# Closing section of the merged-output projection: last weight half, residual add, and the squares and transposes that follow it

A Trainium2 kernel in raw Bass, reviewed for correctness before it was run.

## The reference

~~~python
import jax, jax.numpy as jnp
from jax import lax
import numpy as np
D_MODEL = 1024
BATCH = 1
SEQ = 256
DEPTH = 1
CHUNK = 64
N_MEM = 256
BRANCH_WIDTH = 512
N_BRANCH = 3
HEAD_DIM = 64
FOX_HEADS = BRANCH_WIDTH // HEAD_DIM
CONV_K = 3
CONV_GROUPS = 8
XA_HEADS = 4
XA_HEAD_DIM = BRANCH_WIDTH // XA_HEADS
Q_BLOCK = 128
N_EXPERTS = 32
TOP_K = 4
D_FF = D_MODEL
SWIGLU_ALPHA = 1.702
SWIGLU_LIMIT = 7.0
NORM_EPS = 1e-5
QK_EPS = 1e-6
PROJ_SPLITS = (BRANCH_WIDTH, BRANCH_WIDTH, BRANCH_WIDTH, FOX_HEADS,
               BRANCH_WIDTH, BRANCH_WIDTH, BRANCH_WIDTH, BRANCH_WIDTH, N_BRANCH * D_MODEL)
PROJ_COLS = 7 * BRANCH_WIDTH + FOX_HEADS + N_BRANCH * D_MODEL
kernel_name = 'hybrid_fox_shortconv_memxattn_moe'
def rms_norm(x, g, eps):
    xf = x.astype(jnp.float32)
    y = xf * lax.rsqrt(jnp.mean(xf * xf, axis=-1, keepdims=True) + eps)
    return (y * g.astype(jnp.float32)).astype(x.dtype)
def forgetting_attention(q, k, v, log_f):
    S = q.shape[1]
    Dh = q.shape[-1]
    scale = Dh ** -0.5
    cum = jnp.cumsum(log_f, axis=1).transpose(0, 2, 1)
    outs = []
    for i in range(S // Q_BLOCK):
        q0 = i * Q_BLOCK
        kend = q0 + Q_BLOCK
        qb = q[:, q0:kend]
        kb = k[:, :kend]
        vb = v[:, :kend]
        s = jnp.einsum('bqhd,bkhd->bhqk', qb, kb, preferred_element_type=jnp.float32) * scale
        bias = cum[:, :, q0:kend, None] - cum[:, :, None, :kend]
        t_idx = q0 + jnp.arange(Q_BLOCK)[:, None]
        s_idx = jnp.arange(kend)[None, :]
        s = jnp.where(s_idx <= t_idx, s + bias, -jnp.inf)
        p = jax.nn.softmax(s, axis=-1).astype(vb.dtype)
        outs.append(jnp.einsum('bhqk,bkhd->bqhd', p, vb))
    return jnp.concatenate(outs, axis=1)
def causal_short_conv(u, w):
    S = u.shape[1]
    up = jnp.pad(u, ((0, 0), (CONV_K - 1, 0), (0, 0)))
    y = up[:, 0:S] * w[0]
    for j in range(1, CONV_K):
        y = y + up[:, j:j + S] * w[j]
    return y
def memory_cross_attention(q, mk, mv):
    scale = q.shape[-1] ** -0.5
    s = jnp.einsum('bshd,bmhd->bhsm', q, mk, preferred_element_type=jnp.float32) * scale
    p = jax.nn.softmax(s, axis=-1).astype(mv.dtype)
    return jnp.einsum('bhsm,bmhd->bshd', p, mv)
def clamped_swiglu(h):
    glu, lin = h[..., :D_FF], h[..., D_FF:]
    glu = jnp.minimum(glu, SWIGLU_LIMIT)
    lin = jnp.clip(lin, -SWIGLU_LIMIT, SWIGLU_LIMIT)
    return glu * jax.nn.sigmoid(SWIGLU_ALPHA * glu) * (lin + 1.0)
def moe(x2, w_router, b_router, w_up, b_up, w_down, b_down):
    logits = (x2 @ w_router + b_router).astype(jnp.float32)
    top_vals, top_idx = lax.top_k(logits, TOP_K)
    top_w = jax.nn.softmax(top_vals, axis=-1)
    combine = jnp.einsum('tk,tke->te', top_w,
                         jax.nn.one_hot(top_idx, N_EXPERTS, dtype=jnp.float32)).astype(x2.dtype)
    out = jnp.zeros_like(x2)
    for e in range(N_EXPERTS):
        a = clamped_swiglu(x2 @ w_up[e] + b_up[e])
        out = out + combine[:, e:e + 1] * (a @ w_down[e] + b_down[e])
    return out
def hybrid_layer(x, mem, norm1_g, w_in, b_forget, b_gate, fox_q_g, fox_k_g, conv_w,
                 mem_norm_g, w_mem_kv, xa_q_g, xa_k_g, w_branch, w_out, norm2_g,
                 w_router, b_router, w_up, b_up, w_down, b_down):
    B, S, D = x.shape
    M = mem.shape[1]
    h = rms_norm(x, norm1_g, NORM_EPS)
    p = h @ w_in
    idx = [int(v) for v in np.cumsum(PROJ_SPLITS)[:-1]]
    fq, fk, fv, f_logit, cu, cc, cb, xq, g_logit = jnp.split(p, idx, axis=-1)
    q = rms_norm(fq.reshape(B, S, FOX_HEADS, HEAD_DIM), fox_q_g, QK_EPS)
    k = rms_norm(fk.reshape(B, S, FOX_HEADS, HEAD_DIM), fox_k_g, QK_EPS)
    v = fv.reshape(B, S, FOX_HEADS, HEAD_DIM)
    log_f = jax.nn.log_sigmoid(f_logit.astype(jnp.float32) + b_forget.astype(jnp.float32))
    y_fox = forgetting_attention(q, k, v, log_f).reshape(B, S, BRANCH_WIDTH)
    y_conv = cb * causal_short_conv(cc * cu, conv_w)
    mn = rms_norm(mem, mem_norm_g, NORM_EPS)
    mk, mv = jnp.split(mn @ w_mem_kv, 2, axis=-1)
    mk = rms_norm(mk.reshape(B, M, XA_HEADS, XA_HEAD_DIM), xa_k_g, QK_EPS)
    mv = mv.reshape(B, M, XA_HEADS, XA_HEAD_DIM)
    xq = rms_norm(xq.reshape(B, S, XA_HEADS, XA_HEAD_DIM), xa_q_g, QK_EPS)
    y_mem = memory_cross_attention(xq, mk, mv).reshape(B, S, BRANCH_WIDTH)
    branches = jnp.stack([y_fox, y_conv, y_mem], axis=2)
    proj = jnp.einsum('bsnc,ncd->bsnd', branches, w_branch)
    gates = jax.nn.sigmoid(g_logit.reshape(B, S, N_BRANCH, D) + b_gate)
    merged = jnp.sum(gates * proj, axis=2)
    x1 = x + merged @ w_out
    h2 = rms_norm(x1, norm2_g, NORM_EPS).reshape(B * S, D)
    y = moe(h2, w_router, b_router, w_up, b_up, w_down, b_down).reshape(B, S, D)
    return x1 + y
def setup_inputs(seed: int = 0) -> dict:
    key = jax.random.key(seed)
    ks = jax.random.split(key, 24)
    L = DEPTH
    f32 = jnp.float32
    def nrm(k, shape, scale):
        return jax.random.normal(k, shape, f32) * scale
    return {
        'x': nrm(ks[0], (BATCH, SEQ, D_MODEL), 1.0),
        'mem': nrm(ks[1], (BATCH, N_MEM, D_MODEL), 1.0),
        'norm1_g': 1.0 + nrm(ks[2], (L, D_MODEL), 0.02),
        'w_in': nrm(ks[3], (L, D_MODEL, PROJ_COLS), D_MODEL ** -0.5),
        'b_forget': 3.0 + nrm(ks[4], (L, FOX_HEADS), 0.5),
        'b_gate': nrm(ks[5], (L, N_BRANCH, D_MODEL), 0.1),
        'fox_q_g': 1.0 + nrm(ks[6], (L, HEAD_DIM), 0.02),
        'fox_k_g': 1.0 + nrm(ks[7], (L, HEAD_DIM), 0.02),
        'conv_w': nrm(ks[8], (L, CONV_K, BRANCH_WIDTH), CONV_K ** -0.5),
        'mem_norm_g': 1.0 + nrm(ks[9], (L, D_MODEL), 0.02),
        'w_mem_kv': nrm(ks[10], (L, D_MODEL, 2 * BRANCH_WIDTH), D_MODEL ** -0.5),
        'xa_q_g': 1.0 + nrm(ks[11], (L, XA_HEAD_DIM), 0.02),
        'xa_k_g': 1.0 + nrm(ks[12], (L, XA_HEAD_DIM), 0.02),
        'w_branch': nrm(ks[13], (L, N_BRANCH, BRANCH_WIDTH, D_MODEL), BRANCH_WIDTH ** -0.5),
        'w_out': nrm(ks[14], (L, D_MODEL, D_MODEL), D_MODEL ** -0.5),
        'norm2_g': 1.0 + nrm(ks[15], (L, D_MODEL), 0.02),
        'w_router': nrm(ks[16], (L, D_MODEL, N_EXPERTS), D_MODEL ** -0.5),
        'b_router': nrm(ks[17], (L, N_EXPERTS), 0.01),
        'w_up': nrm(ks[18], (L, N_EXPERTS, D_MODEL, 2 * D_FF), D_MODEL ** -0.5),
        'b_up': nrm(ks[19], (L, N_EXPERTS, 2 * D_FF), 0.01),
        'w_down': nrm(ks[20], (L, N_EXPERTS, D_FF, D_MODEL), D_FF ** -0.5),
        'b_down': nrm(ks[21], (L, N_EXPERTS, D_MODEL), 0.01),
    }
def reference(x, mem, norm1_g, w_in, b_forget, b_gate, fox_q_g, fox_k_g, conv_w,
              mem_norm_g, w_mem_kv, xa_q_g, xa_k_g, w_branch, w_out, norm2_g,
              w_router, b_router, w_up, b_up, w_down, b_down):
    for l in range(DEPTH):
        x = hybrid_layer(x, mem, norm1_g[l], w_in[l], b_forget[l], b_gate[l], fox_q_g[l],
                         fox_k_g[l], conv_w[l], mem_norm_g[l], w_mem_kv[l], xa_q_g[l],
                         xa_k_g[l], w_branch[l], w_out[l], norm2_g[l], w_router[l],
                         b_router[l], w_up[l], b_up[l], w_down[l], b_down[l])
    return x
_drawn_inputs = setup_inputs
def setup_inputs(seed=0):
    import zlib
    import numpy as np
    out = dict(_drawn_inputs(seed))
    spreads = {}
    factors = {'fox_q_g': 3.649,
     'fox_k_g': 14.236,
     'mem_norm_g': 4.431,
     'xa_q_g': 6.778,
     'xa_k_g': 5.674,
     'b_router': 9.037,
     'b_up': 24.32,
     'b_down': 28.024,
     'norm2_g': 3.4}
    for name, (base, spread) in spreads.items():
        noise = np.random.default_rng([zlib.crc32(name.encode()), seed]).standard_normal(out[name].shape)
        drawn = base * np.exp(spread * noise) if base else spread * noise
        out[name] = __import__('jax').numpy.asarray(drawn.astype(out[name].dtype))
    for name, factor in factors.items():
        out[name] = (out[name] * factor).astype(out[name].dtype)
    return out
~~~

## The kernel before

This version failed with a data race:

~~~text
PsumBankConflict: PSUM bank conflict (core 0): DVE READ(acc1) and the earlier PE WRITE(acc1) both use PSUM bank 1, partitions 0-31, and nothing orders them: the earlier instruction is PE instruction #1356 and engine DVE is only synchronized with PE instructions through #1350. Two engines may not access one 2048-byte PSUM bank within the same 32-partition quadrant at the same time, reads included and whether or not their bytes overlap (here partitions 0-127 on PE and 0-127 on DVE): the bank is one single-ported RAM per partition and the hardware does not arbitrate. On trn2 the NEFF runs to completion and NRT reports TRAINIUM_NC_ERROR_TYPE_PSUM_COLLISION (NRT_EXEC_COMPLETED_WITH_ERR, code 1004), a colliding read can return corrupted data and a colliding Activation or DVE write is mostly dropped; measured for every pairing of a PE write, an Activation read or write and a DVE read or write in one block, clean across quadrants and across banks. Order the two with a semaphore wait, or put them on different banks. (neuron-cc's scheduler fences such pairs, in a pass concourse does not run; Tile serializes the accesses to each PSUM bank.)
Prior Instruction I-3859 :  PE Matmult out=[dt.float32@acc1_set+256:[[512, 128], [1, 256]]] in=[dt.float32r@w_hi1_106_set+1792:[[2048, 128], [1, 256]], dt.float32r@z_lo_121_set+896:[[1024, 128], [1, 128]]] start_tensor_calc=False stop_tensor_calc=True tile_size=(128, 128) tile_position=(0, 0)  update:S[half_used]++1
[cut]
~~~

Parts that the change does not touch are left out, as marked.

~~~python
from contextlib import ExitStack
import concourse.bass as bass
from concourse import mybir
F32 = mybir.dt.float32
F32R = mybir.dt.float32r
BF16 = mybir.dt.bfloat16
I32 = mybir.dt.int32
U32 = mybir.dt.uint32
ALU = mybir.AluOpType
ACT = mybir.ActivationFunctionType
AX = mybir.AxisListType.X
P = 128
SEQ = 256
NT = SEQ // P
D = 1024
KD = D // P
W = 512
KB = W // P
FOX_H, FOX_D = 8, 64
MEM_H, MEM_D = 4, 128
NEXP, TOPK, FF = 32, 4, 1024
NORM_EPS, QK_EPS = 1e-5, 1e-6
ALPHA, LIMIT = 1.702, 7.0
SLOTS = 64
EXTRA = (SEQ * TOPK - 1) // SLOTS
EXTRA_COLS = EXTRA + 1
TABLE = NEXP + EXTRA_COLS + 4
UP_ROWS, DOWN_ROWS = 2, 4
UP_CHUNKS, DOWN_CHUNKS = KD // UP_ROWS, KD // DOWN_ROWS
CHUNKS = UP_CHUNKS + DOWN_CHUNKS
RING = 12
WARM_UP, KEEP_UP = 14, (1, 7, 1)
LIST_ITEM = 12
NEG, HUGE = -1.0e30, 3.0e38
C_G1, C_GM, C_G2, C_CONV = 0, 8, 16, 24
C_XQ, C_XK, C_FQ, C_FK, C_BF = 36, 37, 38, 39, 40
C_G2_UP = 41
NCOLS = 49
R_NEG, R_POS, R_END = 64, 96, 104
STAT = [0, 2, 4, 20, 36, 44, 52, 56]
# ... lines 41 to 51 left out
BLOCKS, PIECES = blocks_and_pieces()
NP = len(PIECES)
BLOCK_NO = {b: n for n, b in enumerate(BLOCKS)}
LAST_PIECE = {}
# ... lines 56 to 76 left out
JOBS = auxiliary_jobs()
JOB = {(kind, arg): n for n, (_, kind, arg) in enumerate(JOBS)}
SPLIT_JOBS = [n for n, (_, kind, _) in enumerate(JOBS) if kind in ("hT", "mT", "fox_y", "mem_y", "zT")]
SPLIT_NO = {n: i for i, n in enumerate(SPLIT_JOBS)}
SMAX = [("fox", h) for h in range(FOX_H)] + [("mem", h) for h in range(MEM_H)]
SMAX_NO = {x: n for n, x in enumerate(SMAX)}
CONSTANTS = ["ident", "q_clear", "k_clear", "k_ones", "f_cols", "fox_gain", "xa_gain", "q_hot", "mask0", "mask1",
# ... lines 84 to 86 left out
BYTES = {F32: 4, F32R: 4, BF16: 2, I32: 4, U32: 4}
# ... lines 88 to 100 left out
def hybrid_block(nc, x_d, mem_d, w_in, w_kv, w_branch, w_out, w_up, w_down,
                 cols_d, spread_d, wf_d, wr_d, b_gate, b_up, b_down, out):
    ctx = ExitStack()
    with ctx:
        def sb(name, shape, dt, where=None):
            return (where or always).place(name, shape, dt)
        def sem(name):
            return ctx.enter_context(nc.semaphore(name))
# ... lines 109 to 242 left out
        acc = [ctx.enter_context(nc.psum_tensor(f"acc{b}", [P, W], F32)) for b in range(4)]
        aux = [ctx.enter_context(nc.psum_tensor(f"aux{b}", [P, W], F32)) for b in range(4)]
        bank_glu, bank_lin, bank_cy, bank_t = aux
        pair_bank = [bank_cy, bank_t]
        x_loaded = [sem(f"x_loaded{t}") for t in range(NT)]
# ... lines 248 to 256 left out
        rstd_ready = sem("rstd_ready")
        pool_step = sem("pool_step")
        xs_ready = sem("xs_ready")
        hi_done = sem("hi_done")
        lo_done = sem("lo_done")
        half_used = sem("half_used")
        wf_hi_done = sem("wf_hi_done")
        wf_lo_done = sem("wf_lo_done")
        block_free = [sem(f"block_free{s}") for s in range(2)]
        aux_ready = sem("aux_ready")
        aux_free = [sem(f"aux_free{b}") for b in range(4)]
        part_hi = sem("part_hi")
        squares = sem("squares")
        forget_neg = sem("forget_neg")
        forget_log = sem("forget_log")
        forget_ready = sem("forget_ready")
        k_cum_ready = sem("k_cum_ready")
        max_ready = sem("max_ready")
        exp_ready = sem("exp_ready")
        prob_ready = sem("prob_ready")
        conv_y = sem("conv_y")
        conv_hi = sem("conv_hi")
        merged_done = sem("merged_done")
        last_tile0 = sem("last_tile0")
        last_cols0 = sem("last_cols0")
        x1_ready = sem("x1_ready")
        x1_squared = sem("x1_squared")
        act_step = sem("act_step")
        dve_step = sem("dve_step")
        wr_loaded = sem("wr_loaded")
        x1T_ready = sem("x1T_ready")
        wr_scaled = sem("wr_scaled")
        x1T_act = sem("x1T_act")
        x1T_dve = sem("x1T_dve")
        logit_parts = sem("logit_parts")
        part_act = sem("part_act")
        part_dve = sem("part_dve")
        logits_ready = sem("logits_ready")
        top_ready = sem("top_ready")
        soft_ready = sem("soft_ready")
        chosen_ready = sem("chosen_ready")
        slots_ready = sem("slots_ready")
        extra_ready = sem("extra_ready")
        first_ready = sem("first_ready")
        table_ready = sem("table_ready")
        list_ready = sem("list_ready")
        list_read = sem("list_read")
        xtab_ready = sem("xtab_ready")
        meta_ready = sem("meta_ready")
# ... lines 306 to 337 left out
        stored = sem("stored")
        def block_done(eng, b):
            eng.wait_ge(half_used, 2 * LAST_PIECE[b] + 2)
        def block_read(eng, b):
            eng.wait_ge(block_free[BLOCK_NO[b] % 2], BLOCK_NO[b] // 2 + 1)
# ... lines 343 to 380 left out
        def _(sp):
            def load_piece(p):
                if p >= 4:
                    sp.wait_ge(half_used, 2 * (p - 4) + 2)
                sp.dma_start(raw[p % 4][:], piece_source(p)).then_inc(raw_loaded[p % 4], 16)
            for t in range(NT):
                sp.dma_start(x1[:, t], x_d[t * P:(t + 1) * P, :]).then_inc(x_loaded[t], 16)
            for h, loaded in ((0, raw_half_loaded), (1, raw_loaded[0])):
                sp.dma_start(raw[0][:, 2 * h:2 * h + 2], piece_source(0)[:, 2 * h:2 * h + 2]).then_inc(loaded, 16)
# ... lines 390 to 402 left out
            for p in range(1, NP):
# ... lines 404 to 411 left out
                if p == 33:
                    sp.wait_ge(half_used, 2 * LAST_PIECE[("proj", 1, 1)] + 2)
                    load_next(4)
                if p == 36:
                    sp.wait_ge(brow_used, len(bias_chunks))
                    sp.wait_ge(half_used, 2 * (LAST_PIECE[("gate", 0, 1)] - 1) + 1)
                    load_next(10)
            sp.wait_ge(half_used, 2 * LAST_PIECE[("proj", 0, 1)] + 2)
            load_next(5)
            sp.wait_ge(aux_ready, JOB["zT", 3] + 1)
            for i in range(4):
                sp.wait_ge(half_used, 2 * (NP - 4 + i) + 2)
                load_next(6 + i)
            first_up = w_up[RING // CHUNKS, 0:UP_ROWS * P, :].rearrange("(p j) n -> p j n", p=P)
# ... lines 426 to 449 left out
            for t in range(NT):
                for h in range(2):
                    sp.wait_ge(out_ready, 2 * t + h + 1)
                    sp.dma_start(out[t * P:(t + 1) * P, h * W:(h + 1) * W],
                                 x1[:, t, h * W:(h + 1) * W]).then_inc(stored, 16)
            sp.wait_ge(stored, 16 * 2 * NT)
        @block.gpsimd
# ... lines 457 to 562 left out
        def _(act):
# ... lines 564 to 575 left out
            def split_hi(p, halves=(0, 1)):
                for h in halves:
# ... lines 578 to 582 left out
                    if s >= 4:
                        act.wait_ge(half_used, s - 3)
                    nc.scalar.activation(w_hi[p % 2][:, 2 * h:2 * h + 2], raw[p % 4][:, 2 * h:2 * h + 2],
                                         ACT.Copy).then_inc(hi_done, 1)
# ... lines 587 to 656 left out
            def finish_block(b):
# ... lines 658 to 660 left out
                if kind in ("q", "k", "mk", "xq"):
# ... lines 662 to 665 left out
                    for t in range(NT):
                        nc.scalar.activation(gate[:, t], banks[t][:], ACT.Square).then_inc(squares, 1)
                elif kind in ("v", "mv"):
                    block_done(act, b)
                    dst = v_tok if kind == "v" else mv_tok
                    for t in range(NT):
                        ins = nc.scalar.activation(dst[:, t], banks[t][:], ACT.Copy)
                    ins.then_inc(block_free[n % 2], 1)
                elif kind == "cu":
                    block_done(act, b)
                    for i in range(2):
                        ins = nc.scalar.activation(conv_cu[:, 2 * i:2 * i + 2],
                                                   banks[i][:].rearrange("p (c s) -> p c s", c=2), ACT.Copy)
                    ins.then_inc(block_free[n % 2], 1)
                elif kind == "cb":
                    act.wait_ge(conv_y, 1)
                    nc.scalar.activation(yT_hi[1][:], conv_out[:], ACT.Copy).then_inc(conv_hi, 1)
                elif kind == "gate":
                    block_done(act, b)
                    g = (n - BLOCK_NO[("gate", 1, 0)]) // 2
                    if g == 0:
# ... lines 687 to 691 left out
                    for t in range(NT):
                        ins = nc.scalar.activation(gate[:, t], banks[t][:], ACT.Sigmoid)
                    ins.then_inc(block_free[n % 2], 1)
            bias_steps = [3, 8, 10, 13, 15, 17, 19, 21]
# ... lines 696 to 701 left out
                        for j, kind, arg in jobs_at(-1)[2 * h:2 * h + 2]:
                            finish_job(j, kind, arg)
                    nc.scalar.activation(wf_hi[:], wf[:], ACT.Copy).then_inc(wf_hi_done, 1)
                    for t in range(NT):
                        act.wait_ge(mem_loaded[t], 16)
                        ins = nc.scalar.activation(scratch[t], mem_sb[:, t], ACT.Square, accum_out=ss[:, STAT[1] + t:STAT[1] + t + 1])
                    ins.then_inc(ss_ready[1], 1)
                    nc.scalar.activation(b_raw[:], ident[0:96, 0:1].to_broadcast([96, W]), ACT.Copy,
                                         scale=0.0).then_inc(act_step, 1)
                if step + 1 < NP:
                    split_hi(step + 1)
                if step > 0:
                    for j, kind, arg in jobs_at(step - 1):
                        finish_job(j, kind, arg)
                for b in BLOCKS:
                    if LAST_PIECE[b] == step - 1:
                        finish_block(b)
                if step == bias_steps[-1] + 8:
                    act.wait_ge(brow_used, len(bias_chunks))
                    act.dma_start(wr[:], wr_d).then_inc(wr_loaded, 16)
                if step in bias_steps:
                    bias_rows(bias_steps.index(step))
            for h in range(2):
                for t in range(NT):
                    act.wait_ge(x1_ready, {(0, 0): 1, (0, 1): 2, (1, 0): 3, (1, 1): 5}[h, t])
                    nc.scalar.activation(acc[2 * (1 - h) + t][:], x1[:, t, h * W:(h + 1) * W], ACT.Square,
                                         accum_out=ss[:, STAT[6] + 2 * t + h:STAT[6] + 2 * t + h + 1]).then_inc(x1_squared, 1)
                if h == 0:
                    act.wait_ge(x1T_ready, 1)
                    nc.scalar.activation(x1T_a[:, 0:2], aux[0][:].rearrange("p (k s) -> p k s", k=2), ACT.Copy
                                         ).then_inc(x1T_act, 1)
                else:
                    act.wait_ge(x1T_ready, 5)
                    nc.scalar.activation(x1T_b[:, 1, 2:4], aux[0][:, 0:SEQ].rearrange("p (k s) -> p k s", k=2), ACT.Copy
                                         ).then_inc(x1T_act, 1)
            act.wait_ge(logit_parts, 1)
            nc.scalar.activation(part[:, 0], acc[2][:, 0:P], ACT.Copy).then_inc(part_act, 1)
            act.wait_ge(top_ready, 1)
            for t in range(NT):
                nc.scalar.activation(soft[:, t], logits[:, t], ACT.Exp, bias=ntop[:, t:t + 1]).then_inc(soft_ready, 1)
            act.wait_ge(tok_gathered, 1)
            nc.scalar.activation(xg_tok[:, 0:2 * P], acc[2][:, 0:2 * P], ACT.Copy).then_inc(tok_copied, 1)
            def copy_gathered(n):
                act.wait_ge(gathered, n - 1)
                nc.scalar.activation(xg_tok[:], bank_cy[:], ACT.Copy).then_inc(xg_tok_ready, 1)
            def item(n):
                nc.scalar.activation(ms[:, 0:1], minus_half[:, 0:1], ACT.Sigmoid)
                act.wait_ge(glu_ready, n)
                nc.scalar.activation(sig[:], glu[:], ACT.Sigmoid, scale=ALPHA).then_inc(sig_ready, 1)
# ... lines 751 to 764 left out
        def _(dve):
# ... lines 766 to 772 left out
            def split_lo(p, halves=(0, 1)):
                for h in halves:
                    s = 2 * p + h
                    dve.wait_ge(hi_done, s + 1)
                    nc.vector.tensor_tensor(w_lo[p % 4][:, 2 * h:2 * h + 2], raw[p % 4][:, 2 * h:2 * h + 2],
                                            plain_f32(w_hi[p % 2][:, 2 * h:2 * h + 2]), ALU.subtract).then_inc(lo_done, 1)
            def finish_job(j, kind, arg):
                bank = aux[j % 4]
                free = aux_free[j % 4]
                if kind in ("hT", "mT"):
# ... lines 783 to 790 left out
                elif kind == "logit_f":
                    dve.wait_ge(aux_ready, j + 1)
                    dve.wait_ge(params_loaded, 16 * 3)
                    nc.vector.tensor_scalar(f_tmp[:, 0], bank[0:FOX_H, 0:SEQ], cols[0:FOX_H, C_BF:C_BF + 1], None,
                                            ALU.add).then_inc(free, 1)
                    dve.wait_ge(free, j // 4 + 1)
                    nc.vector.scalar_tensor_tensor(f_tmp[:, 1], f_tmp[:, 0], -1.0, f_tmp[:, 0],
# ... lines 798 to 815 left out
                elif kind in ("fox_s", "mem_s"):
# ... lines 817 to 821 left out
                    if kind == "fox_s":
                        dve.wait_ge(const_built, built("mask1"))
                        nc.vector.tensor_tensor(score[:, n % 2, 0:3 * P], bank[:, 0:3 * P], mask[:],
                                                ALU.add).then_inc(free, 1)
                    else:
                        nc.vector.tensor_copy(score[:, n % 2], bank[:]).then_inc(free, 1)
# ... lines 828 to 879 left out
            def finish_block(b):
                n = BLOCK_NO[b]
                banks = acc[2 * (n % 2):2 * (n % 2) + 2]
                kind = b[0]
                if kind == "cc":
                    block_read(dve, ("cu",))
                    nc.vector.memset(conv_u[:, :, 0:2], 0.0).then_inc(dve_step, 1)
                    steps[0] += 1
                    block_done(dve, b)
                    for i in range(2):
                        ins = nc.vector.tensor_tensor(conv_u[:, 2 * i:2 * i + 2, 2:2 + SEQ],
                                                      banks[i][:].rearrange("p (c s) -> p c s", c=2),
                                                      conv_cu[:, 2 * i:2 * i + 2], ALU.mult)
                    ins.then_inc(block_free[n % 2], 1)
# ... lines 894 to 900 left out
                    for j in (1, 2):
                        dve.wait_ge(dve_step, steps[0])
                        for c in range(KB):
                            tap = cols[:, C_CONV + j * KB + c:C_CONV + j * KB + c + 1]
                            nc.vector.scalar_tensor_tensor(conv_out[:, c], conv_u[:, c, j:j + SEQ], tap,
                                                           conv_out[:, c], ALU.mult, ALU.add).then_inc(dve_step, 1)
                            steps[0] += 1
                elif kind == "cb":
                    dve.wait_ge(dve_step, steps[0])
                    block_done(dve, b)
                    for i in range(2):
                        s = slice(2 * i, 2 * i + 2)
                        ins = nc.vector.tensor_tensor(conv_out[:, s], banks[i][:].rearrange("p (c s) -> p c s", c=2),
                                                      conv_out[:, s], ALU.mult)
                    ins.then_inc(conv_y, 1)
                    dve.wait_ge(conv_hi, 1)
                    nc.vector.tensor_tensor(yT_lo[1][:], conv_out[:], plain_f32(yT_hi[1][:]),
                                            ALU.subtract).then_inc(block_free[n % 2], 1)
                elif kind == "proj":
                    g = (n - BLOCK_NO[("proj", 1, 0)]) // 2
                    half = slice(b[2] * W, (b[2] + 1) * W)
                    block_read(dve, BLOCKS[n - 1])
                    block_done(dve, b)
                    if g < 2:
                        for t in range(NT):
                            ins = nc.vector.tensor_tensor(merged[:, t, half], banks[t][:], gate[:, t], ALU.mult)
                        ins.then_inc(block_free[n % 2], 1)
                    else:
                        for t in range(NT):
                            ins = nc.vector.tensor_tensor(gate[:, t], banks[t][:], gate[:, t], ALU.mult)
                        ins.then_inc(block_free[n % 2], 1)
                        block_read(dve, b)
                        for t in range(NT):
                            ins = nc.vector.tensor_tensor(merged[:, t, half], merged[:, t, half], gate[:, t], ALU.add)
                        ins.then_inc(merged_done, 1)
                elif kind == "out":
                    half = slice(b[1] * W, (b[1] + 1) * W)
                    for t in range(NT):
                        if b[1] == 1 and t == 0:
                            dve.wait_ge(last_tile0, 1)
                        elif b[1] == 1:
                            dve.wait_ge(last_cols0, 1)
                            nc.vector.tensor_tensor(x1[:, t, W:W + SEQ], banks[t][:, 0:SEQ], x1[:, t, W:W + SEQ],
                                                    ALU.add).then_inc(x1_ready, 1)
                            half = slice(W + SEQ, D)
                            block_done(dve, b)
                        else:
                            block_done(dve, b)
                        cols_of_bank = slice(half.start - b[1] * W, W)
                        nc.vector.tensor_tensor(x1[:, t, half], banks[t][:, cols_of_bank], x1[:, t, half],
                                                ALU.add).then_inc(x1_ready, 1)
            for t in range(NT):
                dve.wait_ge(rstd_ready if t else rstd_tile0, 1)
                nc.vector.tensor_scalar(xs[:, t], x1[:, t], rstd[:, STAT[0] + t:STAT[0] + t + 1], None, ALU.mult).then_inc(xs_ready, 1)
            for h in range(2):
                split_lo(0, (h,))
                for j, kind, arg in jobs_at(-1)[2 * h:2 * h + 2]:
                    finish_job(j, kind, arg)
            dve.wait_ge(wf_hi_done, 1)
            nc.vector.tensor_tensor(wf_lo[:], wf[:], plain_f32(wf_hi[:]), ALU.subtract).then_inc(wf_lo_done, 1)
            for step in range(0, NP):
                here = jobs_at(step - 1)
                for j, kind, arg in here:
                    if kind in ("fox_s", "mem_s"):
                        finish_job(j, kind, arg)
                done = [b for b in BLOCKS if LAST_PIECE[b] == step - 1]
                if step + 1 < NP:
                    split_lo(step + 1)
                for b in done:
                    if b[0] in norm_blocks:
                        block_squares(b)
                for j, kind, arg in here:
                    if kind in ("fox_s", "mem_s"):
                        normalise_probs(kind, arg)
                    elif kind != "hT":
                        finish_job(j, kind, arg)
                for b in done:
                    if b[0] in norm_blocks:
                        block_scale(b)
# ... lines 980 to 987 left out
            dve.wait_ge(x1T_ready, 2)
            nc.vector.tensor_copy(x1T_a[:, 2:4], aux[1][:].rearrange("p (k s) -> p k s", k=2)).then_inc(x1T_dve, 1)
            finish_block(("out", 1))
            dve.wait_ge(x1T_ready, 3)
            nc.vector.tensor_copy(x1T_b[:, 0], aux[2][:].rearrange("p (k s) -> p k s", k=KD // 2)).then_inc(x1T_dve, 1)
            dve.wait_ge(x1T_ready, 4)
            nc.vector.tensor_copy(x1T_b[:, 1, 0:2], aux[3][:, 0:SEQ].rearrange("p (k s) -> p k s", k=2)
                                  ).then_inc(x1T_dve, 1)
            dve.wait_ge(logit_parts, 2)
# ... lines 997 to 999 left out
            for t in range(NT):
                ins = nc.vector.scalar_tensor_tensor(logits[:, t], bank_glu[:, t * NEXP:(t + 1) * NEXP],
                                                     rstd[:, STAT[6] + t:STAT[6] + t + 1], spread[:], ALU.mult, ALU.add)
            chained(ins)
            for t in range(NT):
# ... lines 1005 to 1101 left out
            def item(n):
# ... lines 1103 to 1118 left out
                nc.vector.tensor_scalar(pickT[:].rearrange("p t s -> p (t s)"), bank_lin[:, 0:NT * P], 0.0, None,
                                        ALU.is_gt)
                nc.vector.tensor_reduce(slot_w[:], bank_lin[:, 0:NT * P], AX, ALU.add).then_inc(pickT_ready, 1)
                move_gathered(n + 1)
                dve.wait_ge(y_done, n)
# ... lines 1124 to 1137 left out
            for t in range(NT):
                for h in range(2):
                    dve.wait_ge(scattered, 4 * more + (4 * (NEXP - 1) + 2 * t + h + 1))
                    s = slice(h * W, (h + 1) * W)
                    nc.vector.tensor_tensor(x1[:, t, s], acc[2 * t + h][:], x1[:, t, s], ALU.add).then_inc(out_ready, 1)
        @block.tensor
        def _(pe):
# ... lines 1145 to 1151 left out
            def do_job(j, kind, arg):
# ... lines 1153 to 1227 left out
                elif kind == "fox_y":
# ... lines 1229 to 1231 left out
                    for tile in range(NT):
                        for h in (2 * arg, 2 * arg + 1):
# ... lines 1234 to 1238 left out
                            ins = nc.tensor.matmul(bank[rows, queries:SEQ], v_tok[:, tile, h * FOX_D:(h + 1) * FOX_D],
                                                   pT[:, n % 2, p], start=(tile == 0), stop=(tile == 1),
                                                   skip_group_check=True)
                elif kind == "mem_y":
                    bank = bank_of(j)
# ... lines 1244 to 1259 left out
            def piece(p):
                b, half = PIECES[p]
                kind = b[0]
                n = BLOCK_NO[b]
                banks = acc[2 * (n % 2):2 * (n % 2) + 2]
                last = p == LAST_PIECE[b]
                if half == 0 and n >= 2:
                    pe.wait_ge(block_free[n % 2], n // 2)
                if b == ("mk",) and half == 0:
                    job_read("mT", 3)
                if kind == "proj" and b[2] == 0:
                    if b[1] == 0:
                        for pair in range(FOX_H // 2):
# ... lines 1273 to 1275 left out
                    else:
                        for h in range(MEM_H):
                            job_read("mem_y", h)
                if kind == "out" and b[1] == 0:
                    job_read("zT", 2 * half)
                    job_read("zT", 2 * half + 1)
                if kind == "proj":
                    a_hi, a_lo = yT_hi[b[1]], yT_lo[b[1]]
                elif kind in ("mk", "mv"):
                    a_hi, a_lo = mT_hi, mT_lo
                else:
                    a_hi, a_lo = hT_hi, hT_lo
                if kind == "gate" and half == 0:
                    if n == BLOCK_NO[("gate", 1, 0)]:
                        pe.wait_ge(const_built, built("gate_sel"))
                        pe.wait_ge(brow_used, 2)
                    for t in range(NT):
                        nc.tensor.matmul(banks[t][:], gate_sel[:, b[1]], bias_gate[:, b[2] * W:(b[2] + 1) * W],
                                         start=True, stop=False)
                for h in range(2):
                    s = 2 * p + h
                    pe.wait_ge(lo_done, s + 1)
                    if p < 2:
                        job_read("hT", s)
                    if p == NP - 1 and h == 1:
                        for t, c, done in ((0, slice(0, W), last_tile0), (1, slice(0, SEQ), last_cols0),
                                           (1, slice(SEQ, W), half_used)):
                            ts = slice(t * P, (t + 1) * P)
                            for i in range(2):
                                k = half * KB + 2 * h + i
                                wh, wl = w_hi[p % 2][:, 2 * h + i, c], w_lo[p % 4][:, 2 * h + i, c]
                                for m, (a_, w_) in enumerate(((hT_hi[:, k], wh), (hT_hi[:, k], wl), (z_lo[:, k - 4], wh))):
                                    ins = nc.tensor.matmul(banks[t][:, c], a_[:, ts], w_, start=False,
                                                           stop=i == 1 and m == 2,
                                                           skip_group_check=c.start == SEQ)
                            ins.then_inc(done, 1)
                        continue
                    for i in range(2):
                        k = half * KB + 2 * h + i
                        lo_k = z_lo[:, k - 4] if kind == "out" and half == 1 else a_lo[:, k]
                        opening = half == 0 and h == 0 and i == 0
                        closing = last and h == 1 and i == 1
                        wh, wl = w_hi[p % 2][:, 2 * h + i], w_lo[p % 4][:, 2 * h + i]
                        if kind in ("cu", "cc", "cb"):
                            for c in range(KB):
                                dst = banks[c // 2][:, (c % 2) * SEQ:(c % 2 + 1) * SEQ]
                                cs = slice(c * P, (c + 1) * P)
                                for m, (w_, a_) in enumerate(((wh, a_hi), (wh, a_lo), (wl, a_hi))):
                                    ins = nc.tensor.matmul(dst, w_[:, cs], a_[:, k],
                                                           start=opening and m == 0 and c % 2 == 0,
                                                           stop=closing and m == 2, skip_group_check=True)
                        else:
                            for t in range(NT):
                                ts = slice(t * P, (t + 1) * P)
                                for m, (a_, w_) in enumerate(((a_hi[:, k], wh), (a_hi[:, k], wl), (lo_k, wh))):
                                    ins = nc.tensor.matmul(banks[t][:], a_[:, ts], w_,
                                                           start=opening and m == 0 and kind != "gate",
                                                           stop=closing and m == 2)
                    ins.then_inc(half_used, 1)
                    if p == NP - 1:
                        transpose_x1_first()
            def transpose_x1_first():
                pe.wait_ge(x1_ready, 2)
                for g in range(2):
                    pe.wait_ge(aux_free[g], len([j for j in range(len(JOBS)) if j % 4 == g]))
                    for i in range(2):
                        for t in range(NT):
                            k = 2 * g + i
                            ins = nc.tensor.transpose(aux[g][:, i * SEQ + t * P:i * SEQ + (t + 1) * P],
                                                      x1[:, t, k * P:(k + 1) * P], ident[:])
                    ins.then_inc(x1T_ready, 1)
            def transpose_x1_second(t, blocks, bank, ready):
                pe.wait_ge(x1_ready, ready)
                for i, k in enumerate(blocks):
                    ins = nc.tensor.transpose(bank[:, i * P:(i + 1) * P], x1[:, t, k * P:(k + 1) * P], ident[:])
                ins.then_inc(x1T_ready, 1)
            pe.wait_ge(const_built, built("ident"))
            for _ in range(WARM_UP):
                nc.tensor.matmul(acc[0][:, 0:P], ident[:], ident[:], start=True, stop=True)
            for t in range(NT):
                pe.wait_ge(xs_ready, t + 1)
                for g in range(4):
                    for k in (2 * g, 2 * g + 1):
                        ins = nc.tensor.transpose(aux[g][:, (k % 2) * SEQ + t * P:(k % 2) * SEQ + (t + 1) * P],
                                                  xs[:, t, k * P:(k + 1) * P], ident[:])
                    if t == NT - 1:
                        ins.then_inc(aux_ready, 1)
            for p in range(NP):
                piece(p)
                for j, kind, arg in jobs_at(p):
                    do_job(j, kind, arg)
            def logit_products(t, h):
                for i in range(KD // 2):
                    moving = x1T_a[:, i, t * P:(t + 1) * P] if h == 0 else x1T_b[:, t, i]
                    ins = nc.tensor.matmul(acc[2 + t][32 * i:32 * i + 32, 0:P], wr[:, h * (KD // 2) + i], moving,
                                           start=(h == 0), stop=(h == 1), skip_group_check=True)
                return ins
            def keep_up(times):
                for _ in range(times):
                    nc.tensor.matmul(bank_lin[:], ones_bf[0:96], bias_up[:, 0:W], start=True, stop=True)
            pe.wait_ge(x1T_act, 1)
            pe.wait_ge(x1T_dve, 1)
            for bank in (2, 3):
                pe.wait_ge(aux_free[bank], len([j for j in range(len(JOBS)) if j % 4 == bank]))
            transpose_x1_second(0, (4, 5, 6, 7), aux[2], 3)
            transpose_x1_second(1, (4, 5), aux[3], 4)
            transpose_x1_second(1, (6, 7), aux[0], 5)
            pe.wait_ge(x1_squared, 2)
            pe.wait_ge(wr_scaled, 1)
            for t in range(NT):
                logit_products(t, 0)
            pe.wait_ge(const_built, built("tables"))
            pe.wait_ge(x1T_dve, 2)
            logit_products(0, 1).then_inc(logit_parts, 1)
            pe.wait_ge(x1T_dve, 3)
            pe.wait_ge(x1T_act, 2)
            logit_products(1, 1).then_inc(logit_parts, 1)
            keep_up(KEEP_UP[0])
            for t, ready in enumerate((part_act, part_dve)):
                pe.wait_ge(ready, 1)
                ins = nc.tensor.matmul(bank_glu[:, t * NEXP:(t + 1) * NEXP], part[:, t], exp_sel[:, 0:NEXP],
                                       start=True, stop=True, skip_group_check=True)
            ins.then_inc(logits_ready, 1)
            keep_up(KEEP_UP[1])
            pe.wait_ge(chosen_ready, 1)
            hot = [chosen3[:, t, 0] for t in range(NT)]
            nc.tensor.matmul(acc[3][:, 0:NEXP], tri_upto[:], hot[0], start=True, stop=True)
            nc.tensor.matmul(acc[3][:, NEXP:2 * NEXP], ones_bf[:], hot[0], start=True, stop=False)
            nc.tensor.matmul(acc[3][:, NEXP:2 * NEXP], tri_upto[:], hot[1], start=False, stop=True
                             ).then_inc(slots_ready, 1)
            pe.wait_ge(chosen_ready, 2)
# ... lines 1407 to 1411 left out
            def gather(n):
                pe.wait_ge(pick_ready, n + 1)
                for t in range(NT):
                    for half in range(2):
                        ins = nc.tensor.matmul(bank_cy[64 * half:64 * half + 64, :], pick[:, t],
                                               x1[:, t, half * W:(half + 1) * W],
                                               start=(t == 0), stop=(t == NT - 1), skip_group_check=True)
                ins.then_inc(gathered, 1)
            def turn_gathered(n):
# ... lines 1421 to 1427 left out
            def gather_pair(pair):
                bank = pair_bank[pair]
                for t in range(NT):
                    if pair == 0:
                        pe.wait_ge(pick_ready, t + 1)
                    for i in range(2):
                        c = pair * UP_ROWS * P
                        rows = x1[:, t, c:c + UP_ROWS * P].rearrange("s (p j) -> s j p", j=UP_ROWS)[:, i]
                        ins = nc.tensor.matmul(bank[:, i * SLOTS:(i + 1) * SLOTS], rows, pick[:, t],
                                               start=(t == 0 and i == 0), stop=(t == NT - 1), skip_group_check=True)
                ins.then_inc(pair_gathered, 1)
            def gather_rest():
# ... lines 1440 to 1468 left out
            def list_products():
# ... lines 1470 to 1478 left out
                nc.tensor.matmul(bank_t[0:1, 128 + EXTRA_COLS:128 + EXTRA_COLS + 1], ones_f[:, 0:1],
                                 extra[0:32, 0:1], start=True, stop=True).then_inc(list_ready, 1)
            def scatter(n, opening=False):
                pe.wait_ge(pickT_ready, n)
                pe.wait_ge(y_hi_ready, n)
                pe.wait_ge(y_lo_ready, n)
                for t in range(NT):
                    for part in (y_hi, y_lo):
                        for half in range(2):
# ... lines 1488 to 1490 left out
                            if part is y_lo:
                                ins.then_inc(scattered, 1)
            def item(n, slot_of, loads, first_item=False, second_item=False, rows_apart=False,
                     list_item=False):
                def up_product(k, bank, c0):
# ... lines 1496 to 1537 left out
                for bank, c0, done in ((bank_glu, 0, glu_done), (bank_lin, FF, up_done)):
                    for k in range(KD - UP_ROWS, KD):
                        ins = up_product(k, bank, c0)
                    ins.then_inc(done, 1)
                if not first_item:
                    scatter(n - 1, second_item)
# ... lines 1544 to 1590 left out
def kernel(**inputs):
# ... lines 1592 to 1614 left out
    args = [nc.dram_tensor(f"{name}_dram", v.shape, mybir.dt.from_np(v.dtype), kind="ExternalInput").ap()
            for name, v in arrays.items()]
    args.append(nc.dram_tensor("out_dram", (SEQ, D), F32, kind="ExternalOutput").ap())
# ... lines 1618 to 1621 left out
~~~

## The change

The previous version cut token tile 1 of the last output-projection block into two column groups in one PSUM bank, so that the residual add could start on the first group while TensorE finished the second. This version returns to a split by token tile only: tile 0 of the last block signals `last_tile0`, and tile 1 signals the ordinary `half_used`. VectorE adds each whole 512-column bank to the residual, and the `x1_ready` thresholds are renumbered for four adds instead of five. The transposes and squares after it keep their structure.

~~~diff
--- before.py
+++ after.py
@@ -277,9 +277,8 @@
         conv_y = sem("conv_y")
         conv_hi = sem("conv_hi")
         merged_done = sem("merged_done")
         last_tile0 = sem("last_tile0")
-        last_cols0 = sem("last_cols0")
         x1_ready = sem("x1_ready")
         x1_squared = sem("x1_squared")
         act_step = sem("act_step")
         dve_step = sem("dve_step")
@@ -722,9 +721,9 @@
                 if step in bias_steps:
                     bias_rows(bias_steps.index(step))
             for h in range(2):
                 for t in range(NT):
-                    act.wait_ge(x1_ready, {(0, 0): 1, (0, 1): 2, (1, 0): 3, (1, 1): 5}[h, t])
+                    act.wait_ge(x1_ready, 2 * h + t + 1)
                     nc.scalar.activation(acc[2 * (1 - h) + t][:], x1[:, t, h * W:(h + 1) * W], ACT.Square,
                                          accum_out=ss[:, STAT[6] + 2 * t + h:STAT[6] + 2 * t + h + 1]).then_inc(x1_squared, 1)
                 if h == 0:
                     act.wait_ge(x1T_ready, 1)
@@ -937,18 +936,11 @@
                     half = slice(b[1] * W, (b[1] + 1) * W)
                     for t in range(NT):
                         if b[1] == 1 and t == 0:
                             dve.wait_ge(last_tile0, 1)
-                        elif b[1] == 1:
-                            dve.wait_ge(last_cols0, 1)
-                            nc.vector.tensor_tensor(x1[:, t, W:W + SEQ], banks[t][:, 0:SEQ], x1[:, t, W:W + SEQ],
-                                                    ALU.add).then_inc(x1_ready, 1)
-                            half = slice(W + SEQ, D)
-                            block_done(dve, b)
                         else:
                             block_done(dve, b)
-                        cols_of_bank = slice(half.start - b[1] * W, W)
-                        nc.vector.tensor_tensor(x1[:, t, half], banks[t][:, cols_of_bank], x1[:, t, half],
+                        nc.vector.tensor_tensor(x1[:, t, half], banks[t][:], x1[:, t, half],
                                                 ALU.add).then_inc(x1_ready, 1)
             for t in range(NT):
                 dve.wait_ge(rstd_ready if t else rstd_tile0, 1)
                 nc.vector.tensor_scalar(xs[:, t], x1[:, t], rstd[:, STAT[0] + t:STAT[0] + t + 1], None, ALU.mult).then_inc(xs_ready, 1)
@@ -1297,19 +1289,17 @@
                     pe.wait_ge(lo_done, s + 1)
                     if p < 2:
                         job_read("hT", s)
                     if p == NP - 1 and h == 1:
-                        for t, c, done in ((0, slice(0, W), last_tile0), (1, slice(0, SEQ), last_cols0),
-                                           (1, slice(SEQ, W), half_used)):
+                        for t in range(NT):
                             ts = slice(t * P, (t + 1) * P)
                             for i in range(2):
                                 k = half * KB + 2 * h + i
-                                wh, wl = w_hi[p % 2][:, 2 * h + i, c], w_lo[p % 4][:, 2 * h + i, c]
+                                wh, wl = w_hi[p % 2][:, 2 * h + i], w_lo[p % 4][:, 2 * h + i]
                                 for m, (a_, w_) in enumerate(((hT_hi[:, k], wh), (hT_hi[:, k], wl), (z_lo[:, k - 4], wh))):
-                                    ins = nc.tensor.matmul(banks[t][:, c], a_[:, ts], w_, start=False,
-                                                           stop=i == 1 and m == 2,
-                                                           skip_group_check=c.start == SEQ)
-                            ins.then_inc(done, 1)
+                                    ins = nc.tensor.matmul(banks[t][:], a_[:, ts], w_, start=False,
+                                                           stop=i == 1 and m == 2)
+                            ins.then_inc(half_used if t else last_tile0, 1)
                         continue
                     for i in range(2):
                         k = half * KB + 2 * h + i
                         lo_k = z_lo[:, k - 4] if kind == "out" and half == 1 else a_lo[:, k]
@@ -1378,9 +1368,9 @@
             for bank in (2, 3):
                 pe.wait_ge(aux_free[bank], len([j for j in range(len(JOBS)) if j % 4 == bank]))
             transpose_x1_second(0, (4, 5, 6, 7), aux[2], 3)
             transpose_x1_second(1, (4, 5), aux[3], 4)
-            transpose_x1_second(1, (6, 7), aux[0], 5)
+            transpose_x1_second(1, (6, 7), aux[0], 4)
             pe.wait_ge(x1_squared, 2)
             pe.wait_ge(wr_scaled, 1)
             for t in range(NT):
                 logit_products(t, 0)
~~~

## The check

The check is the build for the chip, then a run in the instruction-level simulator with its race detector on. The run must end, and the outputs must be finite and agree with the reference within bounds. The ways it can end:

A. it passes
B. a data race: two accesses to the same memory (SBUF, PSUM or DRAM) that nothing orders, a PSUM bank conflict among them
C. a semaphore race: a wait that different increments can meet, or an increment or clear that is not ordered with a wait and can change what the wait sees
D. deadlock or hang: instructions wait on each other for ever, whether the build finds the cycle, the simulator stops, or the run times out
E. NaN or inf turns up in an output or on the way
F. wrong values: finite, but they differ from the reference by more than the check allows
G. a read of memory that was never written or still holds another tile's data, or an access out of bounds
H. the build refuses the kernel: no space, an operand or instruction that the hardware rules do not allow, or a check of the builder such as low-precision accumulation
I. the chip stops the program with an error

## The review, before the run

**PSUM banks of the last block.** The earlier conflict was VectorE reading `acc1` columns 0–255 while TensorE still wrote columns 256–511 of that bank. In the new loop, tile 0 issues six matmuls into `banks[0]`, and the sixth increments `last_tile0`. Tile 1 then issues six into `banks[1]`, and the sixth increments `half_used`. The error text places this block in `acc0`/`acc1`. VectorE reads `acc0` after `dve.wait_ge(last_tile0, 1)`, when TensorE's remaining writes in the piece go only to `acc1`. It reads `acc1` after `block_done`, which waits for 2·(NP−1)+2 = 2·NP. The PSUM page of the Trainium skill makes bank × quadrant the unit of collision, and different banks are safe. No bank is now read before its last matmul.

**`half_used` count.** The last piece gives one increment for h = 0 in the common path and one for h = 1 in the special branch, so the total is still 2·NP. The SP waits `2 * (NP - 4 + i) + 2` reach 2·NP at i = 3 and are met. `last_tile0` has one increment and one wait.

**`x1_ready` count.** Block `("out", 0)` gives 1 and 2, and `("out", 1)` gives 3 and 4.
- ScalarE waits for `2 * h + t + 1`, which is 1, 2, 3, 4 and matches each (half, tile).
- TensorE waits for 2 in `transpose_x1_first`, then 3, 4 and 4. Blocks 4–7 of tile 0 need the third add; all of blocks 4–7 of tile 1 need the fourth.
- No shown wait still asks for 5. A stale 5 or a leftover `last_cols0` in an omitted line would hang or fail to build. The diff changes all the visible uses.

**ScalarE writes into `acc`.** The squares go to `acc[2 * (1 - h) + t]`. For h = 0 that is `acc2`/`acc3` after adds 1 and 2. For h = 1 it is `acc0` after add 3 and `acc1` after add 4. Each add has read its bank and is itself behind the last TensorE write. TensorE reuses `acc2`/`acc3` for `logit_products` only after `x1_squared` ≥ 2.

**Transposes and `aux` banks.** `x1T_ready` gets two increments from the first group and three from the second. ScalarE's wait for 5 and VectorE's for 3 and 4 match. `aux[0]` is rewritten by the (6, 7) transposes only after `x1T_act` ≥ 1, ScalarE's earlier copy from it. The logits reuse it as `bank_glu` after `x1T_act` ≥ 2.

**Deadlock.** VectorE waits for `x1T_ready` 2 before `finish_block(("out", 1))`. TensorE issues those transposes between h = 0 and h = 1 of the last piece and needs only `x1_ready` 2 and `aux_free`. Its h = 1 needs `lo_done` 2·NP, given by `split_lo(NP - 1)` in the step loop before that VectorE wait. No cycle remains.

**Accumulation groups.** Both tiles opened full-width groups with `start=opening and m == 0`. The closing matmuls write `banks[t][:]` with `start=False` and stop at i = 1, m = 2. The output region is the same throughout, so dropping `skip_group_check` is harmless. The transposes between the halves go to `aux` banks.

**Indices and numerics.** For the last piece k = 6, 7 and `z_lo[:, k - 4]` is 2, 3. The slices `w_hi[p % 2][:, 2 * h + i]` and `w_lo[p % 4][:, 2 * h + i]` are full 512 columns. The three products are the same as in the common path, so the sum is unchanged. The add uses `x1[:, t, half]` and `banks[t][:]`, both 128×512.

**Junk matmuls.** `keep_up` reads `bias_up` and writes `bank_lin`. VectorE's copy from that bank precedes `x1T_dve` 1. The bias rows appear ordered through `brow_used`, the `wr` load and `wr_scaled`. That chain runs partly through omitted lines.

**Least trusted place.** The routing and expert code after the old failure point is mostly omitted, and the previous error would have hidden any fault in it.

A 0.86, B 0.05, C 0.01, D 0.03, E 0.005, F 0.025, G 0.01, H 0.005, I 0.005

Forecast: A

## The result

The version passed the check.

## Why

The change removes the access pattern that the earlier run caught. In that run the named matmul writes `acc1_set+256` and updates `half_used`. It is the last of the old third group, tile 1 with columns 256–511. Each group issues 2 × 3 = 6 matmuls, so the group before it ends at #1356 − 6 = #1350. That is exactly how far the tool says VectorE was synchronized, through the wait on `last_cols0`. VectorE's read of columns 0–255 was not ordered against TensorE's remaining writes to the same bank.

**PSUM banks.** In the new loop each group covers one whole bank.
- Six matmuls write `banks[0]`, and the last of them increments `last_tile0`.
- Six then write `banks[1]`, and the last increments `half_used`, through `ins.then_inc(half_used if t else last_tile0, 1)`.
- VectorE reads the first bank after `dve.wait_ge(last_tile0, 1)` and the second after `block_done(dve, b)`.

While VectorE reads `acc0`, TensorE may still be writing `acc1`. That overlap is across banks, and this run accepts it. Swapping the two semaphores in the `then_inc` would keep the counts but make VectorE wait for tile 1 before it read `acc0`, and a wait for `half_used` 2·NP, such as the last of the SP waits, could pass before tile 1's matmuls had finished (not run).

**Counts of `x1_ready`.** The residual adds now number four, two from each of `("out", 0)` and `("out", 1)`. ScalarE waits for `2 * h + t + 1`, which gives 1, 2, 3 and 4. TensorE waits for 2, 3, 4 and 4. A threshold of 5 left in either place would never have been met, and the program would have stopped there (not run). A 3 in `transpose_x1_second(1, (6, 7), aux[0], 4)` would have stated too weak a wait, although the (4, 5) call before it on the same engine already waits for 4.

**Count of `half_used`.** The last piece still adds one for h = 0 and one for h = 1, so the total stays 2·NP. `block_done` for the last block and the last of the SP waits `2 * (NP - 4 + i) + 2` both need that number.

**Reuse of the accumulators.** The squares write `acc[2 * (1 - h) + t]` only after the add that read that bank. TensorE writes `acc[2 + t]` in `logit_products` only after `pe.wait_ge(x1_squared, 2)`.

**Progress.** TensorE issues `transpose_x1_first()` after h = 0 of the last piece, and it needs only `x1_ready` 2 and `aux_free`. VectorE's wait for `x1T_ready` 2 stands in its code before `finish_block(("out", 1))`, and it can be met because those transposes need no add of that block and come before the h = 1 matmuls.

**Values.** The three products per k are the same; only the column slicing is gone. The pass confirms that the sums agree with the reference within bounds.

The earlier run stopped at the conflict, so it says nothing about the routing and expert code. The pass shows that this code meets the check, but much of it is left out above, so why it is right cannot be read here. No timing is shown, so what the narrower overlap costs is not settled.

## On a chip

The Trainium skill's PSUM page reports accesses by different engines to different banks as clean on trn2, which covers VectorE reading `acc0` while TensorE writes `acc1`. Nothing shown is a chip run, so the rounding of the float32r products on silicon and the actual timing of the closing section remain open.

## The review in hindsight

The review was right. The deciding step was to list, for each bank, the last writing matmul and the first reading add: "No bank is now read before its last matmul." It then recounted every renumbered wait on `x1_ready` against four increments, which closed the most likely side effect of removing one add.

It took the bank pair from the error text without using the instruction numbers beside it. The difference between #1356 and #1350 is one group of six matmuls, which would have confirmed from the printed report that VectorE's read was ordered after the first column group of tile 1 and not after the second. That would have strengthened the argument without altering it.

It placed its remaining doubt in the omitted code that the earlier failure had kept from running. That was a fair place for it, since nothing shown could close it before the run.

## What to carry to other kernels

When a bank's evacuation is split so that it can start early, make the split fall on bank boundaries, or on 32-partition quadrants, and check that each part's read still waits for the last write to that part. Unordered accesses by two engines to disjoint columns of one bank and quadrant still conflict, as the earlier run showed. When such a split is removed, recount every wait on the semaphore whose number of increments has changed, on every engine that waits on it.
